# Decoder block: matrix memory, causal attention, feed-forward, gated per-layer projection

A Trainium2 kernel in Tile, and a series of changes to it. Each change is traced through the code, then its result is given.

`run` streams the weights in 518 chunks through `wst` tiles; `prep` splits each chunk into a rounded `wh` and a remainder `wl`, three chunks ahead of the matmuls that read them. Activations are split in the same way into `blk` tiles, so a product is a sum of float32r matmuls gathered in an `acc` bank of PSUM. Most of the rest, such as norms, rope, attention, memory and gating, is written as Python generators that `side()` advances between chunks by a small time model, and that `force` advances when a matmul lacks an operand. `tc.manual_schedule()` is entered around `run`, Tile supplies the semaphores, and the slots of the `g4`, `blk` and `acc` tags and of the tags in the `tmp` pool pass from tile to tile as the last readers finish.

## The inputs

The reference program's inputs, by name, type and shape:

~~~text
x: float32 [1, 256, 2048]
p: float32 [1, 1, 256, 256]
positions: int32 [1, 256]
attn_norm: float32 [1, 2048]
w_in: float32 [1, 2048, 10248]
b_if: float32 [1, 2, 4]
conv_w: float32 [1, 4, 1024]
conv_b: float32 [1, 1024]
m_out_norm: float32 [1, 1024]
w_up_m: float32 [1, 1024, 2048]
w_up_a: float32 [1, 1024, 2048]
w_out: float32 [1, 2048, 2048]
mlp_norm: float32 [1, 2048]
w_ff1: float32 [1, 2048, 8192]
w_ff2: float32 [1, 8192, 2048]
ple_norm: float32 [1, 2048]
w_ple_gate: float32 [1, 2048, 2048]
w_ple_proj: float32 [1, 256, 2048]
final_norm: float32 [2048]
~~~

## The kernel

This version passes the check below.

~~~python
from contextlib import ExitStack
import numpy as np
import concourse.bass as bass
import concourse.tile as tile
from concourse import mybir
F32 = mybir.dt.float32
F32R = mybir.dt.float32r
I32 = mybir.dt.int32
AF = mybir.ActivationFunctionType
OP = mybir.AluOpType
AX = mybir.AxisListType
D = 2048
T = 256
FF = 8192
EPS = 1e-6
NEG = -3.0e38
MH, MQK, MV = 4, 128, 256
AH, DH = 8, 128
SCALE = 128 ** -0.5
OFF = dict(mq=0, mk=512, mv=1024, mo=2048, mi=3072, mf=3076, aq=3080, ak=4104, av=5128,
           gm=6152, ga=8200)
LOOK = 3
STAGE = 4
BEYOND = 0.3
HOP = 0.14
WARM = 10
ZBUFS = 6
C_G1, C_G2, C_G3, C_G4, C_CW, C_CB, C_MN, C_BIF = 0, 16, 32, 48, 64, 96, 104, 112
NCOL = 113
K_ID, K_CA, K_CB, K_FR, K_SG, NCON = 0, 128, 384, 768, 769, 770
def plan():
    g = []
    for n in range(2):
        g.append(("av", n))
    g += [("mq", 0), ("mk", 0), ("gate", 0), ("mv", 0), ("mv", 1), ("mo", 0), ("mo", 1)]
    for n in range(2):
        g += [("aq", n), ("ak", n)]
    for n in range(4):
        g += [("gm", n), ("um", n)]
    for n in range(4):
        g += [("ga", n), ("ua", n)]
    for n in range(4):
        g.append(("wo", n))
    for j in range(4):
        g += [("f1", 4 * j + n) for n in range(4)] + [("f2", 4 * j + n) for n in range(4)]
    for n in range(4):
        g += [("pp", n), ("pg", n)]
    return g
def pack_weights(w_in, w_up_m, w_up_a, w_out, w_ff1, w_ff2, w_pg, w_pp):
    def rows(w):
        return w.reshape(-1, 2, 128, 512).transpose(0, 2, 1, 3).reshape(-1, 128, 1024)
    def tiles(w):
        t = w.reshape(w.shape[0] // 128, 128, -1, 128).transpose(2, 0, 1, 3)
        return t.reshape(-1, 8, 128, 128).transpose(0, 2, 1, 3).reshape(-1, 128, 1024)
    out = []
    for name, n in plan():
        c = slice(512 * n, 512 * n + 512)
        if name == "gate":
            w = np.zeros((D, 128), np.float32)
            w[:, 0:4] = w_in[:, OFF["mi"]:OFF["mi"] + 4]
            w[:, 32:36] = w_in[:, OFF["mf"]:OFF["mf"] + 4]
        elif name in OFF:
            o = OFF[name] + 512 * n
            w = w_in[:, o:o + 512]
        elif name == "um":
            w = w_up_m[:, c]
        elif name == "ua":
            w = w_up_a[:, c]
        elif name == "wo":
            w = w_out[:, c]
        elif name == "f1":
            w = w_ff1[:, c]
        elif name == "f2":
            j, m = divmod(n, 4)
            w = w_ff2[2048 * j:2048 * j + 2048, 512 * m:512 * m + 512]
        elif name == "pg":
            w = w_pg[:, c]
        else:
            w = w_pp[:, c]
        out.append(rows(w) if name in ("av", "mv") else tiles(w))
    return np.concatenate(out)
class Block:
    def __init__(self, ctx, tc, aps):
        self.tc, self.nc, self.d = tc, tc.nc, aps
        E = ctx.enter_context
        self.cp = E(tc.tile_pool(name="const", bufs=1))
        self.sp = E(tc.tile_pool(name="stage", bufs=STAGE))
        self.wp = E(tc.tile_pool(name="w", bufs=LOOK + 1))
        self.bp = E(tc.tile_pool(name="blk", bufs=36))
        self.gp = E(tc.tile_pool(name="g4", bufs=11))
        self.tp = E(tc.tile_pool(name="tmp", bufs=2))
        self.ps = E(tc.tile_pool(name="ps", bufs=8, space=bass.MemoryType.PSUM))
        self.t = {"act": 0.0, "dve": 0.0, "pe": 0.0}
        self.when = {}
        self.last = 0.0
        self.forcing = False
        self.now = 0
        self.tasks = []
        self.done = set()
        self.open = 0
        self.inside = {}
        self.forced = []
    @staticmethod
    def span(ap):
        lo = ap.offset % ap.ap[0][0]
        return lo, lo + sum(st * (n - 1) for st, n in ap.ap[1:]) + 1
    def ready(self, *aps):
        r = 0.0
        for ap in aps:
            if hasattr(ap, "ap"):
                lo, hi = self.span(ap)
                for a, b, t in self.when.get(ap.name, ()):
                    if a < hi and lo < b:
                        r = max(r, t)
        return r
    def take(self, eng, cost, out, *ins):
        end = max(self.t[eng], self.ready(*ins)) + cost
        self.t[eng] = end
        lo, hi = self.span(out)
        old = self.when.get(out.name, ())
        self.when[out.name] = [w for w in old if not (lo <= w[0] and w[1] <= hi)]
        self.when[out.name].append((lo, hi, end + HOP))
        self.last = max(self.last, end + HOP)
    @staticmethod
    def n(ap):
        r = 1
        for s in ap.shape[1:]:
            r *= s
        return r
    def act(self, out, in_, func, **kw):
        aps = [v for v in kw.values() if hasattr(v, "ap")]
        self.take("act", (self.n(out) + 112 * (1 + len(aps))) / 1200, out, in_, *aps)
        self.nc.scalar.activation(out, in_, func, **kw)
    def copy(self, out, in_):
        self.take("act", (self.n(out) + 112) / 1200, out, in_)
        self.nc.scalar.copy(out, in_)
    def tcopy(self, out, in_):
        self.take("dve", (self.n(out) + 66) / 960, out, in_)
        self.nc.vector.tensor_copy(out, in_)
    def tt(self, out, a, b, op):
        self.take("dve", (self.n(out) + 66) / 960, out, a, b)
        self.nc.vector.tensor_tensor(out, a, b, op=op)
    def ts(self, out, a, s1, s2, op0, op1=None):
        self.take("dve", (self.n(out) + 66) / 960, out, a, s1, s2)
        if op1 is None:
            self.nc.vector.tensor_scalar(out, a, s1, None, op0)
        else:
            self.nc.vector.tensor_scalar(out, a, s1, s2, op0, op1)
    def stt(self, out, a, s, b, op0, op1):
        self.take("dve", (self.n(out) + 120) / 960, out, a, s, b)
        self.nc.vector.scalar_tensor_tensor(out, a, s, b, op0, op1)
    def scan(self, out, a, b, op0, op1):
        self.take("dve", (self.n(out) + 66) / 960, out, a, b)
        self.nc.vector.tensor_tensor_scan(out, a, b, 0.0, op0, op1)
    def rowmax(self, out, in_):
        self.take("dve", (self.n(in_) + 66) / 960, out, in_)
        self.nc.vector.reduce_max(out, in_, axis=AX.X)
    def shuffle(self, out, in_, mask):
        self.take("dve", (self.n(out) + 66) / 960, out, in_)
        self.nc.vector.stream_shuffle(out, in_, mask)
    def recip(self, out, in_):
        self.take("dve", (8 * self.n(out) + 66) / 960, out, in_)
        self.nc.vector.reciprocal(out, in_)
    def mm(self, out, lhsT, rhs, start=True, stop=True):
        passes = 1 if rhs.dtype == F32R else 4
        self.take("pe", passes * max(0.026, self.n(rhs) / 2400 + 0.0025), out, lhsT, rhs)
        self.nc.tensor.matmul(out, lhsT=lhsT, rhs=rhs, start=start, stop=stop)
    def flip(self, out, in_, ident):
        self.take("pe", 0.218, out, in_)
        self.nc.tensor.transpose(out, in_, ident)
    def spawn(self, gen, front=False):
        t = [gen, 0, 0.0]
        if front:
            self.tasks.insert(0, t)
        else:
            self.tasks.append(t)
    def advance(self, t):
        self.last = 0.0
        try:
            w = next(t[0])
            t[1] = self.now + (w or 0)
            if self.last:
                t[2] = self.last
        except StopIteration:
            self.tasks.remove(t)
    def side(self):
        lim = self.t["pe"] + BEYOND
        while True:
            busy = max(self.t["act"], self.t["dve"])
            can = [t for t in self.tasks if t[1] <= self.now and t[2] <= lim]
            if busy >= lim or not can:
                return
            base = min(self.t["act"], self.t["dve"])
            self.advance(min(can, key=lambda t: max(t[2], base)))
            lim = self.t["pe"] + BEYOND
    def force(self, what):
        self.forced.append((self.now, what))
        assert self.tasks, what
        self.forcing = True
        for t in list(self.tasks):
            if t in self.tasks:
                self.advance(t)
        self.forcing = False
    def wait(self, *keys):
        while not all(k in self.done for k in keys):
            yield 1
    def settle(self, *aps):
        while self.ready(*aps) > self.t["pe"] and not self.forcing:
            yield 1
    def bank(self):
        while self.open >= 3:
            yield 1
        self.open += 1
        return self.new_bank()
    def enter(self, kind, limit=2):
        while self.inside.get(kind, 0) >= limit:
            yield 1
        self.inside[kind] = self.inside.get(kind, 0) + 1
    def leave(self, kind):
        self.inside[kind] -= 1
    def free(self):
        self.open -= 1
    def split(self, blk, src, gain=None):
        if gain is None:
            self.copy(blk[:, 0:T], src)
            self.tt(blk[:, T:], src, blk[:, 0:T].bitcast(F32), OP.subtract)
        else:
            self.act(blk[:, 0:T], src, AF.Copy, scale=gain)
            self.stt(blk[:, T:], src, gain, blk[:, 0:T].bitcast(F32), OP.mult, OP.subtract)
    def splits(self, blks, srcs, gains=None):
        prev = None
        for i in range(len(blks) + 1):
            if i < len(blks):
                b, s, g = blks[i], srcs[i], gains[i] if gains else None
                if g is None:
                    self.copy(b[:, 0:T], s)
                else:
                    self.act(b[:, 0:T], s, AF.Copy, scale=g)
            if prev is not None:
                b, s, g = prev
                if g is None:
                    self.tt(b[:, T:], s, b[:, 0:T].bitcast(F32), OP.subtract)
                else:
                    self.stt(b[:, T:], s, g, b[:, 0:T].bitcast(F32), OP.mult, OP.subtract)
            prev = (b, s, g)
            yield
    def blk(self):
        return self.bp.tile([128, 512], F32R, name="blk")
    def dma(self, i):
        if i >= self.nchunk:
            return
        t = self.sp.tile([128, 1024], F32, name="wst")
        self.stage[i] = t
        self.nc.sync.dma_start(out=t, in_=self.d["w"][i])
    def prep(self, i):
        if i >= self.nchunk:
            return
        s = self.stage.pop(i)
        h = self.wp.tile([128, 1024], F32R, name="wh")
        l = self.wp.tile([128, 1024], F32R, name="wl")
        self.t["act"] = max(self.t["act"], self.t["pe"])
        for c in (slice(0, 512), slice(512, 1024)) if i == 0 else (slice(0, 1024),):
            self.copy(h[:, c], s[:, c])
            self.tt(l[:, c], s[:, c], h[:, c].bitcast(F32), OP.subtract)
        self.w[i] = (h, l)
        self.dma(i + STAGE)
    def load_x(self, q, a, b):
        self.nc.sync.dma_start(out=self.x[q][:, a:b], in_=self.d["x"][:, 4 * q + a:4 * q + b])
    def warm_up(self):
        t = self.ps.tile([128, 512], F32, name="acc")
        for _ in range(WARM):
            self.mm(t[:, 0:128], self.ones, self.ones)
    def xt(self, k):
        return self.x[k // 4][:, k % 4]
    def square_in(self, key, src):
        sq = self.tp.tile([128, T], F32, name="sq", bufs=3)
        self.act(sq, src, AF.Square)
        yield
        if key not in self.acc:
            self.acc[key] = self.tp.tile([128, T], F32, name="nacc", bufs=1)
            self.tcopy(self.acc[key], sq)
        else:
            self.tt(self.acc[key], self.acc[key], sq, OP.add)
        self.summed[key] = self.summed.get(key, 0) + 1
    def rsqrt(self, y, v):
        s = self.tp.tile(list(v.shape), F32, name="rs_s")
        self.act(s, v, AF.Sqrt)
        self.recip(y, s)
        self.stt(s, y, -0.5, y, OP.mult, OP.mult)
        self.tt(s, s, v, OP.mult)
        self.stt(y, s, 1.5, y, OP.add, OP.mult)
    def spread(self, col):
        rd = self.tp.tile([128, 2, 128], F32, name="rd", bufs=2)
        self.tt(rd, self.ident[:, None, :].broadcast_to([128, 2, 128]),
                col[:, :, None].broadcast_to([128, 2, 128]), OP.mult)
        return rd
    def stats(self, key):
        while self.summed.get(key, 0) < 16:
            yield 1
        acc = self.acc[key]
        yield from self.settle(acc)
        ps = yield from self.bank()
        for b in range(2):
            self.mm(ps[:, b:b + 1], acc[:, 128 * b:128 * b + 128], self.ones[:, 0:1])
        yield
        v = self.tp.tile([128, 2], F32, name="st_v")
        self.ts(v, ps[:, 0:2], 1.0 / D, EPS, OP.mult, OP.add)
        y = self.cp.tile([128, 2], F32, name=f"r{key}")
        self.rsqrt(y, v)
        self.rcol[key] = y
        rd = self.spread(y)
        yield
        yield from self.settle(rd)
        self.mm(ps[:, 256:512], self.ones, rd.rearrange("p b t -> p (b t)"))
        if key == 4:
            self.rb[key] = ps[:, 256:512]
            return
        yield
        rb = self.tp.tile([128, T], F32, name="rb")
        self.copy(rb, ps[:, 256:512])
        self.free()
        self.rb[key] = rb
        self.done.add(f"rb{key}")
    def by_token(self, g4, key):
        self.tt(g4, g4, self.rb[key][:, None, :].broadcast_to([128, 4, T]), OP.mult)
    def gather(self, dst, ps):
        lo = self.tp.tile([128, T], F32, name="lo", bufs=4)
        self.copy(lo, ps[:, T:512])
        self.tt(dst, ps[:, 0:T], lo, OP.add)
    def new4(self):
        return self.gp.tile([128, 4, T], F32, name="g4")
    def evac_v(self, name, n, ps):
        for b in range(2):
            t = self.bp.tile([128, 512], F32, name="blk")
            self.copy(t, ps[b])
            self.val[name, n, b] = t
        self.spawn(self.scale_v(name, n), front=True)
    def evac(self, name, n, m, ps):
        if name == "gate":
            g = self.tp.tile([128, T], F32, name="gates", bufs=1)[0:36]
            lo = self.tp.tile([128, T], F32, name="lo", bufs=4)
            self.copy(lo[0:36], ps[0:36, T:512])
            self.tt(g, ps[0:36, 0:T], lo[0:36], OP.add)
            self.spawn(self.gates(g), front=True)
        elif name in ("wo", "f2"):
            k = 4 * (n % 4) + m
            x = self.xt(k)
            self.tt(x, x, ps[:, 0:T], OP.add)
            self.tt(x, x, ps[:, T:512], OP.add)
            if name == "wo":
                self.spawn(self.next_operand(2, C_G2, k), front=True)
            elif n >= 12:
                self.spawn(self.next_operand(3, C_G3, k), front=True)
        elif name in ("f1", "pg"):
            while self.inside.get("z", 0) >= ZBUFS:
                self.force((name, n, m))
            self.inside["z"] = self.inside.get("z", 0) + 1
            z = self.tp.tile([128, T], F32, name="z", bufs=ZBUFS)
            self.gather(z, ps)
            self.spawn((self.hidden if name == "f1" else self.ple)(4 * n + m, z), front=True)
        else:
            if m == 0:
                self.val[name, n] = self.new4()
            g4 = self.val[name, n]
            if name == "pp":
                self.copy(g4[:, m], ps[:, 0:T])
            else:
                self.gather(g4[:, m], ps)
            if name == "ua":
                self.spawn(self.merge_a(n, m), front=True)
            elif m == 3 and name != "pp":
                self.spawn({"mq": self.conv, "mk": self.conv, "aq": self.rope, "ak": self.rope,
                            "mo": self.sigm, "gm": self.sigm, "ga": self.sigm,
                            "um": self.merge_m}[name](name, n))
    def col(self, c):
        return self.cols[:, c:c + 1]
    def first_stats(self):
        for k in range(16):
            yield from self.square_in(1, self.xt(k))
            yield
        yield from self.stats(1)
    def halves(self, blk, src, gain=None):
        if gain is None:
            self.copy(blk[:, 0:T], src)
            yield
            self.tt(blk[:, T:], src, blk[:, 0:T].bitcast(F32), OP.subtract)
        else:
            self.act(blk[:, 0:T], src, AF.Copy, scale=gain)
            yield
            self.stt(blk[:, T:], src, gain, blk[:, 0:T].bitcast(F32), OP.mult, OP.subtract)
    def next_operand(self, key, gain, k):
        blk = self.blk()
        yield from self.halves(blk, self.xt(k), self.col(gain + k))
        self.opd[f"u{key}"][k] = blk
        yield
        yield from self.square_in(key, self.xt(k))
        if k == 15:
            yield
            yield from self.stats(key)
    def hidden(self, k, z):
        yield from self.wait("rb2")
        self.tt(z, z, self.rb[2], OP.mult)
        self.stt(z, z, 0.0, z, OP.max, OP.mult)
        yield
        blk = self.blk()
        yield from self.halves(blk, z)
        self.inside["z"] -= 1
        self.opd["hid", k // 16][k % 16] = blk
    def tables(self):
        yield 5
        tab = self.new4()
        pos = tab[0:32, 0].bitcast(I32)
        self.nc.sync.dma_start(out=pos, in_=self.d["pos"].broadcast_to([32, T]))
        yield 2
        ang, n = tab[0:32, 1], tab[0:32, 2]
        self.tcopy(ang, pos)
        self.ts(ang, ang, self.con[0:32, K_FR:K_FR + 1], None, OP.mult)
        self.ts(n, ang, float(np.float32(1.0 / (2.0 * np.pi))), 12582912.0, OP.mult, OP.add)
        self.ts(n, n, -12582912.0, None, OP.add)
        yield
        c1, c2, c3 = 6.25, 0.03125, 0.0019350051879882812
        for c in (c1, c2, c3, 2.0 * np.pi - c1 - c2 - c3):
            self.stt(ang, n, -float(c), ang, OP.mult, OP.add)
        yield
        pi = float(np.nextafter(np.float32(np.pi), np.float32(0)))
        self.ts(ang, ang, pi, -pi, OP.min, OP.max)
        self.sin = self.cp.tile([32, T], F32, name="sin")
        self.cos = self.cp.tile([32, T], F32, name="cos")
        self.act(self.sin, ang, AF.Sin)
        self.act(n, ang, AF.Sin, scale=0.5)
        self.act(n, n, AF.Square)
        self.ts(self.cos, n, -2.0, 1.0, OP.mult, OP.add)
        self.ts(self.sin, self.sin, self.con[0:32, K_SG:K_SG + 1], None, OP.mult)
        self.done.add("rot")
    def scale_v(self, name, n):
        yield from self.wait("rb1")
        for b in range(2):
            t = self.val[name, n, b]
            self.act(t, t, AF.Copy, scale=self.rcol[1][:, b:b + 1])
            yield
        self.done.add(f"{name}{n}")
    def rope(self, name, n):
        yield from self.wait("rb1", "rot")
        g4 = self.val[name, n]
        self.by_token(g4, 1)
        yield
        r = g4[0:32]
        sh = self.new4()[0:32]
        mask = [(i + 16) % 32 for i in range(32)]
        self.shuffle(sh, r, mask)
        yield
        self.tt(sh, sh, self.sin[:, None, :].broadcast_to([32, 4, T]), OP.mult)
        yield
        self.tt(r, r, self.cos[:, None, :].broadcast_to([32, 4, T]), OP.mult)
        yield
        self.tt(r, r, sh, OP.add)
        self.done.add(f"{name}{n}")
        if name == "ak":
            for h in range(4 * n, 4 * n + 4):
                self.spawn(self.attend(h))
    def sigm(self, name, n):
        yield from self.wait("rb1")
        self.by_token(self.val[name, n], 1)
        yield
        yield from self.wait("mem")
        self.act(self.val[name, n], self.val[name, n], AF.Sigmoid)
        self.done.add(f"{name}{n}")
    def conv(self, name, n):
        yield from self.wait("rb1")
        g4 = self.val[name, n]
        self.by_token(g4, 1)
        yield
        a4 = self.new4()
        t0 = 0 if name == "mq" else 4
        w = lambda m, j: self.col(C_CW + 4 * (t0 + m) + j)
        for m in range(4):
            self.act(a4[:, m], g4[:, m], AF.Identity, scale=w(m, 3), bias=self.col(C_CB + t0 + m))
        yield
        for m in range(4):
            for s in (1, 2, 3):
                self.stt(a4[:, m, s:], g4[:, m, 0:T - s], w(m, 3 - s), a4[:, m, s:], OP.mult, OP.add)
            yield
        self.act(g4, a4, AF.Sigmoid)
        yield
        self.stt(a4.rearrange("p m t -> p (m t)"), a4.rearrange("p m t -> p (m t)"),
                 1.0 if name == "mq" else SCALE, g4.rearrange("p m t -> p (m t)"),
                 OP.mult, OP.mult)
        self.val[name, n] = a4
        self.done.add(name)
    def gates(self, g):
        yield from self.wait("rb1", "mq", "mk")
        rows = self.new4()
        self.tt(g, g, self.rb[1][0:36], OP.mult)
        yield
        self.nc.scalar.preload_act_table_set("natural_log_exp_and_others")
        ii, ff, ab, F = (rows[0:4, k] for k in range(4))
        self.act(ii, g[0:4], AF.Identity, bias=self.cols[0:4, C_BIF:C_BIF + 1])
        self.act(ff, g[32:36], AF.Identity, bias=self.cols[32:36, C_BIF:C_BIF + 1])
        yield
        self.act(ab, ff, AF.Abs)
        self.act(ab, ab, AF.Exp, scale=-1.0)
        self.act(ab, ab, AF.Ln, bias=1.0)
        yield
        self.stt(ab, ff, 0.0, ab, OP.min, OP.subtract)
        self.scan(F, self.ones4, ab, OP.mult, OP.add)
        u, M = ii, ff
        self.tt(u, ii, F, OP.subtract)
        yield
        self.scan(M, u, u, OP.max, OP.max)
        self.tt(F, F, M, OP.add)
        self.ts(M, M, -1.0, None, OP.mult)
        yield
        yield from self.settle(u, F)
        ps = yield from self.bank()
        for b in range(2):
            c = slice(128 * b, 128 * b + 128)
            self.flip(ps[:, 4 * b:4 * b + 4], u[:, c], self.ident[0:4, 0:4])
            self.flip(ps[:, 8 + 4 * b:12 + 4 * b], F[:, c], self.ident[0:4, 0:4])
        yield
        self.ucol = self.cp.tile([128, 8], F32, name="ucol")
        self.emcol = self.cp.tile([128, 8], F32, name="emcol")
        self.tcopy(self.ucol, ps[:, 0:8])
        self.act(self.emcol, ps[:, 8:16], AF.Exp, scale=-1.0)
        self.free()
        self.nM = M
        self.den = self.cp.tile([128, 8], F32, name="den")
        self.msq = self.cp.tile([128, 8], F32, name="msq")
        self.num = {}
        for h in range(MH):
            self.spawn(self.memory(h))
        self.spawn(self.read_out())
    def memory(self, h):
        yield from self.wait("mv0" if h < 2 else "mv1")
        yield from self.enter("mem")
        q, k = self.val["mq", 0][:, h], self.val["mk", 0][:, h]
        yield from self.settle(self.nM, q, k)
        bc = yield from self.bank()
        self.mm(bc[:, 0:256], self.ident[0:4, h:h + 1].broadcast_to([4, 128]), self.nM)
        yield
        dm = self.tp.tile([128, 384], F32, name="dm")
        self.tt(dm[:, 0:256], bc[:, 0:256], self.maskA, OP.add)
        self.tt(dm[:, 256:384], bc[:, 128:256], self.maskA[:, 0:128], OP.add)
        self.free()
        yield
        self.act(dm[:, 0:256], dm[:, 0:256], AF.Exp, bias=self.ucol[:, h:h + 1])
        self.act(dm[:, 256:384], dm[:, 256:384], AF.Exp, bias=self.ucol[:, 4 + h:5 + h])
        st = yield from self.bank()
        self.mm(st[:, 0:256], k[:, 0:128], q)
        self.mm(st[:, 256:384], k[:, 128:256], q[:, 128:256])
        yield
        self.tt(dm, st[:, 0:384], dm, OP.mult)
        self.free()
        yield
        yield from self.settle(dm)
        nm = yield from self.bank()
        v = [self.val["mv", h // 2, b] for b in range(2)]
        for f in range(2):
            c = slice(256 * (h % 2) + 128 * f, 256 * (h % 2) + 128 * f + 128)
            self.mm(nm[:, 256 * f:256 * f + 256], v[0][:, c], dm[:, 0:256], stop=False)
            self.mm(nm[:, 256 * f + 128:256 * f + 256], v[1][:, c], dm[:, 256:384], start=False)
        d = yield from self.bank()
        one = self.ones[:, 0:1]
        self.mm(d[:, 0:1], dm[:, 0:128], one)
        self.mm(d[:, 1:2], dm[:, 128:256], one, stop=False)
        self.mm(d[:, 1:2], dm[:, 256:384], one, start=False)
        yield
        sq = self.tp.tile([128, 512], F32, name="nsq")
        self.act(sq, nm, AF.Square)
        nu = self.bp.tile([128, 512], F32, name="blk")
        self.tcopy(nu, nm)
        self.num[h] = nu
        self.free()
        yield
        self.tt(sq[:, 0:256], sq[:, 0:256], sq[:, 256:512], OP.add)
        yield
        yield from self.settle(sq)
        for b in range(2):
            self.mm(d[:, 2 + b:3 + b], sq[:, 128 * b:128 * b + 128], one)
        yield
        self.tcopy(self.den[:, 2 * h:2 * h + 2], d[:, 0:2])
        self.tcopy(self.msq[:, 2 * h:2 * h + 2], d[:, 2:4])
        self.free()
        self.done.add(f"mem{h}")
        self.leave("mem")
    def read_out(self):
        yield from self.wait(*[f"mem{h}" for h in range(MH)])
        w = lambda k: self.tp.tile([128, 8], F32, name=k, bufs=1)
        nd, t, rr = w("ro_n"), w("ro_t"), w("ro_r")
        self.act(nd, self.den, AF.Abs)
        self.tt(nd.rearrange("p (h b) -> p h b", b=2), nd.rearrange("p (h b) -> p h b", b=2),
                self.emcol.rearrange("p (b h) -> p h b", b=2), OP.max)
        self.ts(nd, nd, 3.0e38, None, OP.min)
        self.recip(nd, nd)
        self.stt(t, self.msq, 1.0 / MV, nd, OP.mult, OP.mult)
        self.tt(t, t, nd, OP.mult)
        self.ts(t, t, EPS, None, OP.add)
        self.rsqrt(rr, t)
        self.tt(rr, rr, nd, OP.mult)
        self.done.add("mem")
        yield
        yield from self.wait("mo0", "mo1")
        for h in range(MH):
            rd = self.spread(rr[:, 2 * h:2 * h + 2])
            yield
            yield from self.settle(rd)
            ps = yield from self.bank()
            self.mm(ps[:, 0:256], self.ones, rd.rearrange("p b t -> p (b t)"))
            yield
            for f in range(2):
                k = 2 * h + f
                a = self.tp.tile([128, T], F32, name="hmt", bufs=2)
                self.stt(a, self.num[h][:, 256 * f:256 * f + 256], self.col(C_MN + k),
                         ps[:, 0:256], OP.mult, OP.mult)
                self.tt(a, a, self.val["mo", k // 4][:, k % 4], OP.mult)
                self.opd["hm"][k] = self.blk()
                self.split(self.opd["hm"][k], a)
                if f:
                    self.free()
                yield
    def attend(self, h):
        n, m = divmod(h, 4)
        q, k = self.val["aq", n][:, m], self.val["ak", n][:, m]
        yield from self.enter("att")
        yield from self.settle(q, k)
        ps = yield from self.bank()
        self.mm(ps[:, 0:128], q[:, 0:128], k[:, 0:128])
        self.mm(ps[:, 128:384], q[:, 128:256], k)
        yield
        s = self.tp.tile([128, 384], F32, name="as")
        self.tt(s, ps[:, 0:384], self.maskB, OP.add)
        self.free()
        mx = self.tp.tile([128, 4], F32, name="amx")
        self.rowmax(mx[:, 0:1], s[:, 0:128])
        self.rowmax(mx[:, 1:2], s[:, 128:384])
        self.ts(mx[:, 0:2], mx[:, 0:2], -SCALE, None, OP.mult)
        yield
        for b, c in enumerate((slice(0, 128), slice(128, 384))):
            self.act(s[:, c], s[:, c], AF.Exp, scale=SCALE, bias=mx[:, b:b + 1],
                     accum_out=mx[:, 2 + b:3 + b])
        yield
        self.recip(mx[:, 2:4], mx[:, 2:4])
        self.ts(s[:, 0:128], s[:, 0:128], mx[:, 2:3], None, OP.mult)
        self.ts(s[:, 128:384], s[:, 128:384], mx[:, 3:4], None, OP.mult)
        yield
        yield from self.settle(s)
        tr = yield from self.bank()
        for b in range(3):
            c = slice(128 * b, 128 * b + 128)
            self.flip(tr[:, c], s[:, c], self.ident)
        yield
        pt = self.tp.tile([128, 384], F32, name="apt")
        self.copy(pt, tr[:, 0:384])
        self.free()
        yield
        yield from self.settle(pt)
        o = yield from self.bank()
        c = slice(128 * m, 128 * m + 128)
        self.mm(o[:, 0:256], self.val["av", n, 0][:, c], pt[:, 0:256], stop=False)
        self.mm(o[:, 128:256], self.val["av", n, 1][:, c], pt[:, 256:384], start=False)
        yield
        self.opd["ha"][h] = self.blk()
        self.split(self.opd["ha"][h], o[:, 0:T])
        self.free()
        self.leave("att")
    def merge_m(self, name, n):
        yield from self.wait(f"gm{n}")
        m4 = self.val["um", n]
        self.tt(m4, m4, self.val.pop(("gm", n)), OP.mult)
        self.done.add(f"um{n}")
    def merge_a(self, n, m):
        yield from self.wait(f"ga{n}", f"um{n}")
        a = self.val["ua", n][:, m]
        self.tt(a, a, self.val["ga", n][:, m], OP.mult)
        self.tt(a, a, self.val["um", n][:, m], OP.add)
        yield
        blk = self.blk()
        yield from self.halves(blk, a)
        self.opd["mg"][4 * n + m] = blk
    def ple(self, k, z):
        yield from self.wait("rb3")
        self.tt(z, z, self.rb[3], OP.mult)
        yield
        self.act(z, z, AF.Sigmoid)
        yield
        x = self.xt(k)
        self.tt(z, z, self.val["pp", k // 4][:, k % 4], OP.mult)
        self.tt(x, x, z, OP.add)
        self.inside["z"] -= 1
        yield
        yield from self.square_in(4, x)
        self.act(x, x, AF.Copy, scale=self.col(C_G4 + k))
    def load_p(self):
        pin = self.new4()
        self.nc.sync.dma_start(out=pin[:, 0:2], in_=self.d["p"])
        yield 4
        for k in range(2):
            self.opd["p"][k] = self.blk()
            self.split(self.opd["p"][k], pin[:, k])
            yield
    def operand(self, name, n):
        return {"um": "hm", "ua": "ha", "wo": "mg", "f1": "u2", "f2": ("hid", n // 4),
                "pg": "u3", "pp": "p"}.get(name, "u1")
    @staticmethod
    def depth(name):
        return {"um": 8, "ua": 8, "pp": 2}.get(name, 16)
    def units(self, name, c):
        if name in ("av", "mv"):
            return [(0, 2 * c), (0, 2 * c + 1)]
        return [divmod(8 * c + u, self.depth(name)) for u in range(8)]
    def new_bank(self):
        return self.ps.tile([128, 512], F32, name="acc")
    def run(self):
        nc, d = self.nc, self.d
        groups = plan()
        chunks = []
        for name, n in groups:
            c = {"gate": 2, "um": 4, "ua": 4, "pp": 1}.get(name, 8)
            chunks += [(name, n, i, c) for i in range(c)]
        self.nchunk = len(chunks)
        assert self.nchunk == d["w"].shape[0]
        self.stage, self.w, self.val, self.acc, self.rb, self.rcol = {}, {}, {}, {}, {}, {}
        self.summed = {}
        self.opd = {k: {} for k in ("u1", "u2", "u3", "hm", "ha", "mg", "p")}
        for j in range(4):
            self.opd["hid", j] = {}
        self.ones = self.cp.tile([128, 128], F32, name="ones")
        nc.vector.memset(self.ones, 1.0)
        self.warm_up()
        nc.scalar.preload_act_table_set("sqrt_and_others")
        self.x = {q: self.new4() for q in range(4)}
        t = self.sp.tile([128, 1024], F32, name="wst")
        self.stage[0] = t
        self.load_x(0, 0, 1)
        self.cols = self.cp.tile([128, NCOL], F32, name="cols")
        nc.scalar.dma_start(out=self.cols, in_=d["cols"])
        nc.sync.dma_start(out=t[:, 0:512], in_=d["w"][0][:, 0:512])
        self.load_x(0, 1, 2)
        nc.sync.dma_start(out=t[:, 512:1024], in_=d["w"][0][:, 512:1024])
        self.load_x(0, 2, 4)
        for q in range(1, 4):
            self.dma(q)
            self.load_x(q, 0, 4)
        self.con = self.cp.tile([128, NCON], F32, name="con")
        self.ident = self.con[:, K_ID:K_ID + 128]
        self.maskA = self.con[:, K_CA:K_CA + 256]
        self.maskB = self.con[:, K_CB:K_CB + 384]
        self.ones4 = self.cp.tile([4, T], F32, name="ones4")
        nc.vector.memset(self.ones4, 1.0)
        def load_u(k):
            self.opd["u1"][k] = self.blk()
            self.split(self.opd["u1"][k], self.xt(k), self.col(C_G1 + k))
        load_u(0)
        self.prep(0)
        load_u(1)
        self.prep(1)
        for k in range(2, 4):
            load_u(k)
        self.prep(2)
        self.spawn(self.first_stats())
        self.spawn(self.tables())
        banks = {}
        for i, (name, n, c, nch) in enumerate(chunks):
            self.now = i
            if i < 6:
                load_u(2 * i + 4)
                load_u(2 * i + 5)
            if c == 0 and name == "ua":
                self.x[n] = self.new4()
                self.load_x(n, 0, 4)
            if i == 2:
                nc.sync.dma_start(out=self.con, in_=d["con"])
            if c == 0 and (name, n) == ("f2", 8):
                self.spawn(self.load_p())
            self.prep(i + LOOK)
            h, l = self.w.pop(i)
            src = self.opd[self.operand(name, n)]
            units = self.units(name, c)
            for m, k in units:
                while k not in src:
                    self.force((name, n, c))
            if name in ("av", "mv"):
                if c == 0:
                    banks = [self.new_bank() for _ in range(2)]
                order = [(u, p, b) for u in range(2) for p in range(3) for b in range(2)]
                if c == nch - 1:
                    order = [(u, p, b) for b in range(2) for u in range(2) for p in range(3)]
                for u, p, b in order:
                    k = units[u][1]
                    wt = (h, h, l)[p][:, 512 * u:512 * u + 512]
                    o = T * (p == 1) + 128 * b
                    self.mm(banks[b], src[k][:, o:o + 128], wt, start=k == 0 and p == 0,
                            stop=k == 15 and p == 2)
                if c == nch - 1:
                    self.evac_v(name, n, banks)
            else:
                nk = self.depth(name)
                for u, (m, k) in enumerate(units):
                    if k == 0:
                        ps = self.new_bank()
                    wc = slice(128 * u, 128 * u + 128)
                    a = src[k]
                    if name == "pp":
                        self.mm(ps[:, 0:T], h[:, wc], a[:, 0:T], start=k == 0, stop=False)
                        self.mm(ps[:, 0:T], h[:, wc], a[:, T:], start=False, stop=False)
                    else:
                        self.mm(ps, h[:, wc], a, start=k == 0, stop=False)
                    self.mm(ps[:, 0:T], l[:, wc], a[:, 0:T], start=False, stop=k == nk - 1)
                    if k == nk - 1:
                        self.evac(name, n, m, ps)
            self.side()
        while self.tasks:
            self.force("end")
        self.finish()
    def finish(self):
        self.forcing = True
        for _ in self.stats(4):
            pass
        for k, n in ((0, 1), (1, 1), (2, 2), (4, 4), (8, 4), (12, 4)):
            t = self.x[k // 4][:, k % 4:k % 4 + n]
            self.tt(t, t, self.rb[4][:, None, :].broadcast_to([128, n, T]), OP.mult)
            self.nc.sync.dma_start(out=self.d["out"][:, k:k + n], in_=t)
def body(tc, aps):
    with ExitStack() as ctx:
        b = Block(ctx, tc, aps)
        ctx.enter_context(tc.manual_schedule())
        b.run()
        return b
def lay_out(x, p, positions, attn_norm, w_in, b_if, conv_w, conv_b, m_out_norm, w_up_m, w_up_a,
            w_out, mlp_norm, w_ff1, w_ff2, ple_norm, w_ple_gate, w_ple_proj, final_norm):
    f = np.float32
    tiles = lambda v: np.asarray(v).reshape(-1, 128).T
    feat = lambda a: np.ascontiguousarray(
        np.asarray(a).T.reshape(-1, 128, T).transpose(1, 0, 2))
    bif = np.zeros((128, 1), f)
    bif[0:4, 0] = np.asarray(b_if)[0, 0]
    bif[32:36, 0] = np.asarray(b_if)[0, 1]
    cw = np.asarray(conv_w)[0].reshape(4, 8, 128).transpose(2, 1, 0).reshape(128, 32)
    cols = np.concatenate([tiles(attn_norm), tiles(mlp_norm), tiles(ple_norm), tiles(final_norm),
                           cw, tiles(conv_b), tiles(m_out_norm), bif], axis=1)
    con = np.zeros((128, NCON), f)
    con[:, K_ID:K_ID + 128] = np.eye(128, dtype=f)
    i = np.arange(128)
    con[:, K_CA:K_CA + 128][i[None, :] < i[:, None]] = NEG
    con[:, K_CB:K_CB + 128][i[None, :] > i[:, None]] = NEG
    con[:, K_CB + 256:K_CB + 384][i[None, :] > i[:, None]] = NEG
    con[0:32, K_FR] = f(500000.0) ** (-(np.arange(32) % 16).astype(f) * f(2.0) / f(32.0))
    con[0:16, K_SG], con[16:32, K_SG] = -1.0, 1.0
    c = np.ascontiguousarray
    return {
        "x": feat(np.asarray(x)[0]), "p": feat(np.asarray(p)[0, 0]),
        "pos": c(np.asarray(positions).reshape(1, T)), "cols": c(cols), "con": con,
        "w": pack_weights(*[np.asarray(w)[0] for w in (w_in, w_up_m, w_up_a, w_out, w_ff1, w_ff2,
                                                       w_ple_gate, w_ple_proj)]),
    }
def kernel(**inputs):
    import concourse.bacc as _bacc
    import concourse.tile as _tile
    from concourse.bass_utils import run_bass_kernel_spmd as _run
    nc = _bacc.Bacc("TRN2", target_bir_lowering=False, num_devices=1)
    arrays = lay_out(**inputs)
    aps = {n: nc.dram_tensor(n, a.shape, mybir.dt.from_np(a.dtype), kind="ExternalInput").ap()
           for n, a in arrays.items()}
    aps["out"] = nc.dram_tensor("out_0_dram", (128, 16, T), F32, kind="ExternalOutput").ap()
    with _tile.TileContext(nc) as tc:
        body(tc, aps)
    r = _run(nc, [arrays], core_ids=[0])
    out = np.asarray(r.results[0]["out_0_dram"])
    return np.ascontiguousarray(out.transpose(1, 0, 2).reshape(D, T).T)[None]
~~~

## The check

Each version is built for the chip and then run in the instruction-level simulator with its race detector on. The run must end, and the outputs must be finite and agree with the reference within bounds. A version can fail by a data race (a PSUM bank conflict among them), a semaphore race, a deadlock, NaN or inf, wrong values, a read of memory that it has not written, or a refusal by the build. The simulator fills memory that was never written with NaN and refuses most reads of bytes that still belong to an earlier tile. Tile gives a tile its slot at its first write; tiles of one tag take their slots in the order in which the code first writes them, while other ready work may be reordered; a deadlock over slots is found when the kernel is built.

## Change 1, to the kernel above

~~~diff
--- before.py
+++ after.py
@@ -21,7 +21,7 @@
            gm=6152, ga=8200)
 LOOK = 3
 STAGE = 4
-BEYOND = 0.3
+BEYOND = 0.4
 HOP = 0.14
 WARM = 10
 ZBUFS = 6
@@ -100,6 +100,7 @@
         self.open = 0
         self.inside = {}
         self.forced = []
+        self.rest = None
     @staticmethod
     def span(ap):
         lo = ap.offset % ap.ap[0][0]
@@ -186,7 +187,7 @@
     def side(self):
         lim = self.t["pe"] + BEYOND
         while True:
-            busy = max(self.t["act"], self.t["dve"])
+            busy = max(self.t["act"], self.t["dve"] + (1.14 if self.rest else 0.0))
             can = [t for t in self.tasks if t[1] <= self.now and t[2] <= lim]
             if busy >= lim or not can:
                 return
@@ -259,11 +260,15 @@
         h = self.wp.tile([128, 1024], F32R, name="wh")
         l = self.wp.tile([128, 1024], F32R, name="wl")
         self.t["act"] = max(self.t["act"], self.t["pe"])
-        for c in (slice(0, 512), slice(512, 1024)) if i == 0 else (slice(0, 1024),):
-            self.copy(h[:, c], s[:, c])
-            self.tt(l[:, c], s[:, c], h[:, c].bitcast(F32), OP.subtract)
+        self.copy(h, s)
         self.w[i] = (h, l)
-        self.dma(i + STAGE)
+        self.rest = (l, s, h)
+    def prep_rest(self, i):
+        if self.rest:
+            l, s, h = self.rest
+            self.tt(l, s, h.bitcast(F32), OP.subtract)
+            self.rest = None
+            self.dma(i + STAGE)
     def load_x(self, q, a, b):
         self.nc.sync.dma_start(out=self.x[q][:, a:b], in_=self.d["x"][:, 4 * q + a:4 * q + b])
     def warm_up(self):
@@ -749,21 +754,27 @@
         def load_u(k):
             self.opd["u1"][k] = self.blk()
             self.split(self.opd["u1"][k], self.xt(k), self.col(C_G1 + k))
-        load_u(0)
-        self.prep(0)
-        load_u(1)
-        self.prep(1)
-        for k in range(2, 4):
+        s, h, l = self.stage.pop(0), *(self.wp.tile([128, 1024], F32R, name=k) for k in ("wh", "wl"))
+        self.w[0] = (h, l)
+        for k in range(2):
             load_u(k)
-        self.prep(2)
+            c = slice(512 * k, 512 * k + 512)
+            self.copy(h[:, c], s[:, c])
+            self.tt(l[:, c], s[:, c], h[:, c].bitcast(F32), OP.subtract)
+        self.dma(STAGE)
+        for i in range(1, LOOK):
+            self.prep(i)
+            load_u(2 * i)
+            self.prep_rest(i)
+            load_u(2 * i + 1)
         self.spawn(self.first_stats())
         self.spawn(self.tables())
         banks = {}
         for i, (name, n, c, nch) in enumerate(chunks):
             self.now = i
-            if i < 6:
-                load_u(2 * i + 4)
-                load_u(2 * i + 5)
+            if 2 * i + 7 < 16:
+                load_u(2 * i + 6)
+                load_u(2 * i + 7)
             if c == 0 and name == "ua":
                 self.x[n] = self.new4()
                 self.load_x(n, 0, 4)
@@ -774,7 +785,7 @@
             self.prep(i + LOOK)
             h, l = self.w.pop(i)
             src = self.opd[self.operand(name, n)]
-            units = self.units(name, c)
+            units, out = self.units(name, c), []
             for m, k in units:
                 while k not in src:
                     self.force((name, n, c))
@@ -791,7 +802,7 @@
                     self.mm(banks[b], src[k][:, o:o + 128], wt, start=k == 0 and p == 0,
                             stop=k == 15 and p == 2)
                 if c == nch - 1:
-                    self.evac_v(name, n, banks)
+                    out.append((self.evac_v, name, n, banks))
             else:
                 nk = self.depth(name)
                 for u, (m, k) in enumerate(units):
@@ -806,8 +817,11 @@
                         self.mm(ps, h[:, wc], a, start=k == 0, stop=False)
                     self.mm(ps[:, 0:T], l[:, wc], a[:, 0:T], start=False, stop=k == nk - 1)
                     if k == nk - 1:
-                        self.evac(name, n, m, ps)
+                        out.append((self.evac, name, n, m, ps))
             self.side()
+            self.prep_rest(i + LOOK)
+            for f, *args in out:
+                f(*args)
         while self.tasks:
             self.force("end")
         self.finish()
~~~

The change splits `prep` into a copy and a later subtraction in `prep_rest`, queues evacuations until after `side()`, interleaves the opening loads differently, and raises `BEYOND` to 0.4. Two things are to be checked: whether every `l` tile is written by `prep_rest` before its chunk's matmuls read it, and whether banks held for the queued evacuations leave enough `acc` slots for the tasks in `side()`.

In the chunk loop `self.prep(i + LOOK)` emits `self.copy(h, s)` and leaves `self.rest = (l, s, h)`; after the matmuls and `side()`, `self.prep_rest(i + LOOK)` emits the subtraction into `l`. Chunk `i + 3` pops that pair three trips later. The opening writes both halves of chunk 0's `l` directly and gives chunks 1 and 2 a `prep_rest` each. Every `l` is written before its reader, and `self.dma(i + STAGE)` follows both reads of `s`.

`pp` has depth 2, so one chunk completes four results and `out` holds four banks; `av` and `mv` hold two, other groups one. `bank()` lets tasks open three. At most seven of eight `acc` slots are held, and `out` is emptied before the next chunk opens a bank.

Evacuations after `side()` leave tasks their share: a chunk models 2.6 µs of tensor time against 1.14 µs of subtraction. `blk` peaks at sixteen `u1`, eight `ha` and twelve `mg`, 36 of 36. `g4` needs no more than nine of eleven for `um` 0 to 3, `ga` 0, `ua` 0, `ga` 1 and two `x` tiles.

Verdict: it passes the check.

Result: the version passed the check.

## Change 2, on top of change 1

~~~diff
--- before.py
+++ after.py
@@ -20,7 +20,7 @@
 OFF = dict(mq=0, mk=512, mv=1024, mo=2048, mi=3072, mf=3076, aq=3080, ak=4104, av=5128,
            gm=6152, ga=8200)
 LOOK = 3
-STAGE = 4
+STAGE = 3
 BEYOND = 0.4
 HOP = 0.14
 WARM = 10
@@ -78,7 +78,8 @@
         else:
             w = w_pp[:, c]
         out.append(rows(w) if name in ("av", "mv") else tiles(w))
-    return np.concatenate(out)
+    a = np.concatenate(out)
+    return np.ascontiguousarray(a.reshape(-1, 2, 128, 1024).transpose(0, 2, 1, 3))
 class Block:
     def __init__(self, ctx, tc, aps):
         self.tc, self.nc, self.d = tc, tc.nc, aps
@@ -87,7 +88,7 @@
         self.sp = E(tc.tile_pool(name="stage", bufs=STAGE))
         self.wp = E(tc.tile_pool(name="w", bufs=LOOK + 1))
         self.bp = E(tc.tile_pool(name="blk", bufs=36))
-        self.gp = E(tc.tile_pool(name="g4", bufs=11))
+        self.gp = E(tc.tile_pool(name="g4", bufs=9))
         self.tp = E(tc.tile_pool(name="tmp", bufs=2))
         self.ps = E(tc.tile_pool(name="ps", bufs=8, space=bass.MemoryType.PSUM))
         self.t = {"act": 0.0, "dve": 0.0, "pe": 0.0}
@@ -228,47 +229,38 @@
         else:
             self.act(blk[:, 0:T], src, AF.Copy, scale=gain)
             self.stt(blk[:, T:], src, gain, blk[:, 0:T].bitcast(F32), OP.mult, OP.subtract)
-    def splits(self, blks, srcs, gains=None):
-        prev = None
-        for i in range(len(blks) + 1):
-            if i < len(blks):
-                b, s, g = blks[i], srcs[i], gains[i] if gains else None
-                if g is None:
-                    self.copy(b[:, 0:T], s)
-                else:
-                    self.act(b[:, 0:T], s, AF.Copy, scale=g)
-            if prev is not None:
-                b, s, g = prev
-                if g is None:
-                    self.tt(b[:, T:], s, b[:, 0:T].bitcast(F32), OP.subtract)
-                else:
-                    self.stt(b[:, T:], s, g, b[:, 0:T].bitcast(F32), OP.mult, OP.subtract)
-            prev = (b, s, g)
-            yield
     def blk(self):
         return self.bp.tile([128, 512], F32R, name="blk")
-    def dma(self, i):
+    def dma(self, p):
+        if 2 * p >= self.nchunk:
+            return
+        t = self.sp.tile([128, 2, 1024], F32, name="wst")
+        self.stage[p] = t
+        if p:
+            self.nc.sync.dma_start(out=t, in_=self.d["w"][p])
+    def load_w(self, p, a, b):
+        t = self.stage[p].rearrange("p c n -> p (c n)")
+        src = self.d["w"][p].rearrange("p c n -> p (c n)")
+        self.nc.sync.dma_start(out=t[:, a:b], in_=src[:, a:b])
+    def prep(self, i, parts=1):
         if i >= self.nchunk:
             return
-        t = self.sp.tile([128, 1024], F32, name="wst")
-        self.stage[i] = t
-        self.nc.sync.dma_start(out=t, in_=self.d["w"][i])
-    def prep(self, i):
-        if i >= self.nchunk:
-            return
-        s = self.stage.pop(i)
+        s = self.stage[i // 2][:, i % 2]
         h = self.wp.tile([128, 1024], F32R, name="wh")
         l = self.wp.tile([128, 1024], F32R, name="wl")
-        self.t["act"] = max(self.t["act"], self.t["pe"])
-        self.copy(h, s)
         self.w[i] = (h, l)
         self.rest = (l, s, h)
+        self.t["act"] = max(self.t["act"], self.t["pe"])
+        if parts == 1:
+            self.copy(h, s)
     def prep_rest(self, i):
         if self.rest:
             l, s, h = self.rest
             self.tt(l, s, h.bitcast(F32), OP.subtract)
             self.rest = None
-            self.dma(i + STAGE)
+            if i % 2:
+                del self.stage[i // 2]
+                self.dma(i // 2 + STAGE)
     def load_x(self, q, a, b):
         self.nc.sync.dma_start(out=self.x[q][:, a:b], in_=self.d["x"][:, 4 * q + a:4 * q + b])
     def warm_up(self):
@@ -686,6 +678,8 @@
         self.tt(z, z, self.rb[3], OP.mult)
         yield
         self.act(z, z, AF.Sigmoid)
+        if k == 15:
+            self.nc.scalar.preload_act_table_set("sqrt_and_others")
         yield
         x = self.xt(k)
         self.tt(z, z, self.val["pp", k // 4][:, k % 4], OP.mult)
@@ -722,7 +716,7 @@
             c = {"gate": 2, "um": 4, "ua": 4, "pp": 1}.get(name, 8)
             chunks += [(name, n, i, c) for i in range(c)]
         self.nchunk = len(chunks)
-        assert self.nchunk == d["w"].shape[0]
+        assert self.nchunk == 2 * d["w"].shape[0]
         self.stage, self.w, self.val, self.acc, self.rb, self.rcol = {}, {}, {}, {}, {}, {}
         self.summed = {}
         self.opd = {k: {} for k in ("u1", "u2", "u3", "hm", "ha", "mg", "p")}
@@ -733,18 +727,19 @@
         self.warm_up()
         nc.scalar.preload_act_table_set("sqrt_and_others")
         self.x = {q: self.new4() for q in range(4)}
-        t = self.sp.tile([128, 1024], F32, name="wst")
-        self.stage[0] = t
+        self.dma(0)
         self.load_x(0, 0, 1)
         self.cols = self.cp.tile([128, NCOL], F32, name="cols")
         nc.scalar.dma_start(out=self.cols, in_=d["cols"])
-        nc.sync.dma_start(out=t[:, 0:512], in_=d["w"][0][:, 0:512])
+        self.load_w(0, 0, 512)
         self.load_x(0, 1, 2)
-        nc.sync.dma_start(out=t[:, 512:1024], in_=d["w"][0][:, 512:1024])
+        self.load_w(0, 512, 1024)
         self.load_x(0, 2, 4)
+        self.load_w(0, 1024, 2048)
         for q in range(1, 4):
-            self.dma(q)
             self.load_x(q, 0, 4)
+            if q < STAGE:
+                self.dma(q)
         self.con = self.cp.tile([128, NCON], F32, name="con")
         self.ident = self.con[:, K_ID:K_ID + 128]
         self.maskA = self.con[:, K_CA:K_CA + 256]
@@ -754,14 +749,14 @@
         def load_u(k):
             self.opd["u1"][k] = self.blk()
             self.split(self.opd["u1"][k], self.xt(k), self.col(C_G1 + k))
-        s, h, l = self.stage.pop(0), *(self.wp.tile([128, 1024], F32R, name=k) for k in ("wh", "wl"))
-        self.w[0] = (h, l)
+        self.prep(0, 2)
+        l, s, h = self.rest
+        self.rest = None
         for k in range(2):
             load_u(k)
             c = slice(512 * k, 512 * k + 512)
             self.copy(h[:, c], s[:, c])
             self.tt(l[:, c], s[:, c], h[:, c].bitcast(F32), OP.subtract)
-        self.dma(STAGE)
         for i in range(1, LOOK):
             self.prep(i)
             load_u(2 * i)
~~~

The change stages weights as pairs of chunks in three larger slots, cuts `g4` to nine buffers, removes `splits`, and preloads the square-root tables in `ple`. Two things are to be checked: whether nine `g4` slots cover all tiles live together in the emitted order, and whether each `wst` half is loaded before `prep` reads it and its slot refilled only after both halves are consumed.

`self.x`, `tab`, `mq` and `mk` take seven `g4` slots. Each `a4` and `rows` waits for `rb1`, so for the sixteen squares that end `self.x`. From `mo` 0 to `ak` 1 lie 48 chunks, each modelling 2.6 µs of tensor time against 1.14 µs of `prep_rest`; `memory` needs about 8 µs of vector time there, so `a4` and `rows` are gone. Two `mo`, four query and key tiles, one `sh` and `gm` 0 make eight. Later `um` 0 to 3, `ga` 0, `ua` 0, `ga` 1 and two `x` are nine at most, because `merge_a` for `n` 0 runs in the eight chunks of `ga` 1, ahead of `ua` 1. At the end four `x`, `pin` and four `pp` are nine at most.

`load_w` fills all 2048 columns of pair 0, and `dma` loads pairs 1 and 2 whole. `prep(i)` reads `self.stage[i // 2][:, i % 2]`. Only an odd `i` reaches `self.dma(i // 2 + STAGE)`, after the copies and subtractions of both halves. The 518 chunks make 259 pairs, so no half is left over.

Verdict: it passes the check.

Result: the version passed the check.

## Change 3, on top of change 2

~~~diff
--- before.py
+++ after.py
@@ -87,8 +87,8 @@
         self.cp = E(tc.tile_pool(name="const", bufs=1))
         self.sp = E(tc.tile_pool(name="stage", bufs=STAGE))
         self.wp = E(tc.tile_pool(name="w", bufs=LOOK + 1))
-        self.bp = E(tc.tile_pool(name="blk", bufs=36))
-        self.gp = E(tc.tile_pool(name="g4", bufs=9))
+        self.bp = E(tc.tile_pool(name="blk", bufs=35))
+        self.gp = E(tc.tile_pool(name="g4", bufs=10))
         self.tp = E(tc.tile_pool(name="tmp", bufs=2))
         self.ps = E(tc.tile_pool(name="ps", bufs=8, space=bass.MemoryType.PSUM))
         self.t = {"act": 0.0, "dve": 0.0, "pe": 0.0}
~~~

The change takes one buffer from the `blk` pool, leaving 35, and adds one to the `g4` pool, making ten. Two things are to be checked: whether SBUF has room in each partition for the resulting pools, and whether 35 `blk` slots suffice for the blocks live together, such as those of `u1`, `ha` and `mg`, without a circular wait.

Per partition the pools take 7.25 KiB for `const`, 24 for `stage`, 32 for `w`, 70 for `blk`, 40 for `g4` and 34.3 for `tmp`, in all 207.5 KiB. The Trainium skill's SBUF page gives about 208 KiB as usable, so the pools fit.

The sixteen `u1` blocks are read until `ga` 3, and the first of them has its last read in that group's chunk 6 (`m` 3, `k` 0). The eight `ha` blocks wait for `ua` 3, and `mg` blocks for `wo`. `merge_a` for `n` 0 and 1 holds eight `mg` blocks. The four tasks for `n` 2 exist when `ga` 3 starts; they need 2.7 µs of vector time before their copies, a chunk leaves about 1 µs, and they begin during `ua` 2. Their copies are emitted before chunk 3.

16 + 8 + 8 + 3 fills all 35 slots. The copy for `m` 0 then waits, at the head of ScalarE's FIFO queue, for a `u1` release. That release needs chunk 6's matmuls, which need their `self.copy(h, s)`, emitted in chunk 3 behind the waiting copy. The circle is closed.

Verdict: it deadlocks.

Result: the version deadlocked.

~~~text
DeadlockException: Deadlock detected!
Tile blk_4987 (needed by I-4988, InstTensorCopy from kernel.py::138) is waiting for a slot of tag 'blk' (without tag= or offset=, a tile's tag is its name) of pool 'blk' (bufs=35); all of that tag's slots are held by blk_117, blk_122, blk_130, blk_136, blk_142, blk_146, blk_149, blk_152, blk_175, blk_178, blk_197, blk_200, blk_222, blk_225, blk_244, blk_247, blk_2666, blk_2729, blk_2905, blk_3002, blk_3126, blk_3248, blk_3324, blk_3409, blk_4361, blk_4363, blk_4365, blk_4367, blk_4671, blk_4673, blk_4675, blk_4677, blk_4981, blk_4983, blk_4985.
Tile wst_5019 (needed by I-5020, InstDMACopy from kernel.py::240) is waiting for a slot of tag 'wst' (without tag= or offset=, a tile's tag is its name) of pool 'stage' (bufs=3); all of that tag's slots are held by wst_4850, wst_4906, wst_4960.
[cut]
~~~
